# A change to a kernel

A Trainium2 kernel in raw Bass. Each change is traced through the code before it is run; then its result is given, and at the end why.

## The inputs

From the reference program:

~~~python
D_MODEL = 1024
BATCH = 1
SEQ = 256
DEPTH = 2
CHUNK = 64
Q_BLOCK = 128
N_MIXERS = 2
EPS = 1e-6
A_HEADS = 8
A_LAT = 128
IDX_HEADS = 8
IDX_DIM = 64
TOPK_MAX = 256
A_Q_COLS = A_HEADS * A_LAT
A_IN_COLS = A_Q_COLS + A_LAT + IDX_HEADS * IDX_DIM + IDX_DIM + IDX_HEADS
B_HEADS = D_MODEL // 256
B_DK = D_MODEL // B_HEADS
B_DV = 2 * B_DK
B_IN_COLS = 2 * D_MODEL + 2 * (B_HEADS * B_DV)
ROPE_BASE = 10000.0
D_FF = 2816
CONV_W = 3
N_A = (DEPTH + N_MIXERS - 1) // N_MIXERS
N_B = DEPTH // N_MIXERS
DEPTH_2 = 1
D_INNER = 2 * D_MODEL
SSD_HEAD_DIM = 64
SSD_HEADS = D_INNER // SSD_HEAD_DIM
SSD_GROUPS = 4
SSD_HEADS_PER_GROUP = SSD_HEADS // SSD_GROUPS
SSD_STATE = 128
CONV_WIDTH = 4
CHUNK_2 = 128
XBC_WIDTH = D_INNER + 2 * SSD_GROUPS * SSD_STATE
DT_MIN = 0.001
DT_MAX = 0.1
POOL_WINDOWS = (2, 4, 8, 16)
POOL_GROUPS = len(POOL_WINDOWS)
POOL_WIDTH = D_MODEL
POOL_GROUP_WIDTH = POOL_WIDTH // POOL_GROUPS
N_BRANCHES = 2
D_FF_2 = 4 * D_MODEL
N_MOD = 6
NORM_EPS = 1e-5
def setup_inputs(seed=0):
    out = dict(first_inputs(seed))
    for name, value in second_inputs(seed + 1).items():
        if name != "x":
            out[name + "_2"] = value
    return out
def setup_inputs(seed=0):
    import zlib
    import numpy as np
    out = dict(_drawn_inputs(seed))
    spreads = {}
    factors = {'a_q_g': 8.0,
     'a_k_g': 7.49,
     'b_out_g': 5.631,
     'f_conv_b': 4.674,
     'b_ada_2': 3.62,
     'norm_mix_w_2': 2.911,
     'conv_b_2': 36.677,
     'd_skip_2': 156.948,
     'ssd_norm_w_2': 5.224,
     'norm_mlp_w_2': 3.694}
    for name, (base, spread) in spreads.items():
        noise = np.random.default_rng([zlib.crc32(name.encode()), seed]).standard_normal(out[name].shape)
        drawn = base * np.exp(spread * noise) if base else spread * noise
        out[name] = __import__('jax').numpy.asarray(drawn.astype(out[name].dtype))
    for name, factor in factors.items():
        out[name] = (out[name] * factor).astype(out[name].dtype)
    return out
~~~

## The kernel

This version passes the check below. Parts that the changes do not touch are left out, as marked.

~~~python
from contextlib import ExitStack
import numpy as np
import concourse.bass as bass
from concourse import mybir
F32 = mybir.dt.float32
F32R = mybir.dt.float32r
BF16 = mybir.dt.bfloat16
ALU = mybir.AluOpType
ACT = mybir.ActivationFunctionType
AX = mybir.AxisListType
P = 128
SEQ, DM = 256, 1024
NT = DM // P
NB = SEQ // P
FF_PAIRS = 2816 // P
MLP_TILES = 4 * DM // P
# ... lines 17 to 19 left out
EPS_A, EPS_B = 1e-6, 1e-5
# ... lines 21 to 24 left out
RING = 6
SLAB = 8 * P
# ... lines 27 to 29 left out
S_B = S_FFN0 + 3 * FF_PAIRS
S_BOUT = S_B + 12 * HEADS_B
S_FFN1 = S_BOUT + 2 * NT
S_DT = S_FFN1 + 3 * FF_PAIRS
S_GRP = S_DT + 1
S_GATE = S_GRP + 12 * GROUPS
GATES_FIRST = 12
S_POOL = S_GATE + GATES_FIRST
S_MERGE = S_GATE + 2 * NT + 2
# ... lines 39 to 44 stand in the diff
    ("ffn0", 8 * FF_PAIRS), ("ffn1", 8 * FF_PAIRS), ("out_g", 16), ("b_ada", 48), ("mix_w", NT),
    ("grp", 38 * GROUPS), ("dt_bias", 1), ("a_log", 1), ("pool_scale", NT), ("mlp_w", NT), ("final_w", NT),
]
COL, PARAMS = {}, 0
for _name, _w in _widths:
    COL[_name] = PARAMS
    PARAMS += _w
_widths = [("ident", P), ("ones", P), ("halves", 2), ("dup", P), ("cos", SEQ), ("sin", SEQ), ("decay", HEADS_B * SEEN),
           ("admit", SEEN), ("tri", SEEN), ("ramp", 4 * 16)]
# ... lines 54 to 57 left out
def val(base, it=None, step=0):
    return base if it is None else it * step + base
class Steps:
    def __init__(self, eng, sem):
        self.eng, self.sem, self.n, self.it, self.per = eng, sem, 0, None, 0
# ... lines 63 to 67 left out
        self.it, self.per, self.start = it, per, self.n
    def leave(self, turns):
        assert self.n - self.start == self.per, (self.n - self.start, self.per)
        self.n, self.it, self.per = self.start + self.per * turns, None, 0
def build(nc, x, stream, ada, c_rows, params, consts, out):
    ctx = ExitStack()
    with ctx:
# ... lines 75 to 78 left out
        w_raw = sb("w_raw", [P, RING, SLAB])
        w_hi = sb("w_hi", [P, RING, SLAB], F32R)
        w_lo = sb("w_lo", [P, RING, SLAB], F32R)
# ... lines 82 to 84 left out
        b_hi, b_lo = b_both[:, :, 0], b_both[:, :, 1]
        n_both, n_hi, n_lo = b_both[:, NT:2 * NT], b_hi[:, NT:2 * NT], b_lo[:, NT:2 * NT]
# ... lines 87 to 91 left out
        sq = sb("sq", [P, NT, SEQ])
# ... lines 93 to 95 left out
        rs_var, rs_root, rs_t = (sb(f"rs_{n}", [P, 24]) for n in ("var", "root", "t"))
# ... lines 97 to 100 left out
        eps_cols = {EPS_A: eps_col[:, 0:1], EPS_B: eps_col[:, 1:2]}
# ... lines 102 to 104 left out
        ps = ctx.enter_context(nc.psum_tensor("ps", [P, 8, 512], F32))
        top = [0]
        def area(*shape):
            n = int(np.prod(shape))
            piece = arena[:, top[0]:top[0] + n]
            top[0] += n
            assert top[0] <= ARENA, top[0]
            names = " ".join(f"d{i}" for i in range(len(shape)))
            if len(shape) == 1:
                return piece
            return piece.rearrange(f"p ({names}) -> p {names}", **{f"d{i}": s for i, s in enumerate(shape)})
# ... lines 116 to 121 left out
        w_landed = [sem(f"w_landed{i}") for i in range(RING)]
        w_hi_ready, w_lo_ready = sem("w_hi_ready"), sem("w_lo_ready")
        w_used = sem("w_used")
# ... lines 125 to 128 left out
        var_ready, root_ready = sem("var_ready"), sem("root_ready")
        diag_ready, spread_ready, inv_ready = sem("diag_ready"), sem("spread_ready"), sem("inv_ready")
        vec_step, act_step = sem("vec_step"), sem("act_step")
        down_done = sem("down_done")
        RS = [0, 5, 6, 11, 12, 17]
        RS_KEYS, RS_INDEX, RS_Q, RS_Q_LATE, RS_RET, RS_SSD, RS_FINAL = 1, 2, 3, 4, 7, 13, 18
        VARS = [RS[0], RS_KEYS, RS_INDEX, RS_Q, RS_Q_LATE, RS[2], RS_FINAL, RS_FINAL + 1]
# ... lines 136 to 144 left out
        def split_hi(act, s, it=None, ds=0):
            act.wait_ge(w_landed[s % RING], val(16 * (s // RING + 1), it, 16 * ds // RING))
            if s >= RING:
                act.wait_ge(w_used, val(s - RING + 1, it, ds))
            act.activation(w_hi[:, s % RING], w_raw[:, s % RING], ACT.Copy).then_inc(w_hi_ready, 1)
        def split_lo(dve, s, it=None, ds=0):
            dve.wait_ge(w_hi_ready, val(s + 1, it, ds))
            dve.tensor_tensor(w_lo[:, s % RING], w_raw[:, s % RING], w_hi[:, s % RING].bitcast(F32),
                              ALU.subtract).then_inc(w_lo_ready, 1)
        def slab_ready(pe, s, it=None, ds=0):
            pe.wait_ge(w_lo_ready, val(s + 1, it, ds))
        def mm3(pe, o, wh, wl, xh, xl, start, stop, shared=False):
            pe.matmul(o, wh, xh, start=start, stop=False, skip_group_check=shared)
            pe.matmul(o, wh, xl, start=False, stop=False, skip_group_check=shared)
            return pe.matmul(o, wl, xh, start=False, stop=stop, skip_group_check=shared)
        def slab_gemm(pe, s, o, hi, lo, it=None, ds=0, first=True, last=True, each=None):
# ... lines 161 to 167 left out
            mm.then_inc(w_used, 1)
        def two_slabs(pe, s, outs, hi, lo, each):
            slab_ready(pe, s + 1)
            for k in range(NT):
                each(k)
                t = slice(k * P, (k + 1) * P)
                for i, o in enumerate(outs):
                    n = (s + i) % RING
                    mm = mm3(pe, o, w_hi[:, n, t], w_lo[:, n, t], hi[:, k], lo[:, k], k == 0, k == NT - 1)
                    if k == NT - 1:
                        mm.then_inc(w_used, 1)
        def both_slab(pe, s, bank, both, it=None, ds=0, first=True, last=True):
# ... lines 180 to 184 left out
            mm.then_inc(w_used, 1)
        def down_slab(pe, s, hi, lo, first, last, it=None, ds=0, tiles=range(NT)):
            slab_ready(pe, s, it, ds)
            for m in tiles:
# ... lines 189 to 192 left out
                if last and m in (1, 3, 5):
                    mm.then_inc(down_done, 1)
            if m == NT - 1:
                mm.then_inc(w_used, 1)
# ... lines 197 to 211 left out
        def add_squares(dve, i, j, n, base):
            dve.wait_ge(sq_added, base)
            dve.tensor_tensor(sq[:, i:i + n].rearrange("p m t -> p (m t)"), sq[:, i:i + n].rearrange("p m t -> p (m t)"),
                              sq[:, j:j + n].rearrange("p m t -> p (m t)"), ALU.add).then_inc(sq_added, 1)
# ... lines 216 to 226 left out
        def add_four(dve, n, per, it):
            for i, width in enumerate((2, 1)):
                dve.wait_ge(sq_added, val(n + i, it, per))
                dve.tensor_tensor(sq[:, 0:width].rearrange("p m t -> p (m t)"), sq[:, 0:width].rearrange("p m t -> p (m t)"),
                                  sq[:, width:2 * width].rearrange("p m t -> p (m t)"), ALU.add).then_inc(sq_added, 1)
# ... lines 232 to 241 left out
        def act_root(act, r, n):
            act.wait_ge(var_ready, VARS.index(r) + 1)
            act.activation(rs_root[:, 0:n], rs_var[:, 0:n], ACT.Abs_reciprocal_sqrt).then_inc(root_ready, 1)
        def rsqrt(dve, step, r, n, o, done=None):
            dve.wait_ge(root_ready, r + 1)
            step(dve.scalar_tensor_tensor(out=rs_t[:, 0:n], in0=rs_root[:, 0:n], scalar=-0.5, in1=rs_root[:, 0:n],
                                          op0=ALU.mult, op1=ALU.mult))
            step(dve.tensor_tensor(rs_t[:, 0:n], rs_t[:, 0:n], rs_var[:, 0:n], ALU.mult))
            ins = dve.scalar_tensor_tensor(out=o, in0=rs_t[:, 0:n], scalar=1.5, in1=rs_root[:, 0:n],
                                           op0=ALU.add, op1=ALU.mult)
            if done:
                ins.then_inc(done, 1)
            else:
                step(ins)
        def row_root(act, r, sums, at, bank, n, eps, it=None):
            act.wait_ge(sums, at)
            act.activation(row_y, ps[:, bank, 0:SEQ], ACT.Abs_reciprocal_sqrt, bias=eps_cols[eps], scale=1.0 / n).then_inc(root_ready, 1)
        def row_inv(dve, step, r, bank, n, eps, o, done, it=None):
            dve.wait_ge(root_ready, val(r + 1, it, 1))
            step(dve.scalar_tensor_tensor(out=row_t, in0=row_y, scalar=-0.5 / n, in1=row_y, op0=ALU.mult, op1=ALU.mult))
            step(dve.scalar_tensor_tensor(out=row_t, in0=ps[:, bank, 0:SEQ], scalar=n * eps, in1=row_t, op0=ALU.add, op1=ALU.mult))
            dve.scalar_tensor_tensor(out=o, in0=row_t, scalar=1.5, in1=row_y, op0=ALU.add, op1=ALU.mult).then_inc(done, 1)
        def load_root_table(act, v):
            act.activation(table_probe[:, v:v + 1], ones[:, 0:1], ACT.Abs_reciprocal_sqrt).then_inc(act_step, 1)
        def act_inv(act, v):
            act_root(act, RS[v], NB)
            act.wait_ge(spread_ready, 1)
            act.activation(inv[:, :], ps[:, sum_bank(v), SEQ:2 * SEQ], ACT.Copy).then_inc(inv_ready, 1)
# ... lines 270 to 273 left out
        def vec_inv(dve, step, v, eps):
            dve.wait_ge(sum_ready, v + 1)
            dve.tensor_scalar(rs_var[:, 0:NB], token_sums(sum_bank(v)), 1.0 / DM, eps, ALU.mult, ALU.add).then_inc(var_ready, 1)
# ... lines 277 to 279 left out
        def act_prep_pair(act, v, j, g):
            for m in (2 * j, 2 * j + 1):
                if g:
                    act.wait_ge(res_ready, NT * v + m + 1)
                    act.activation(a_hi[:, m], res[:, m], ACT.Copy, scale=pcol(g, m)).then_inc(a_hi_ready, 1)
            act.wait_ge(res_ready, NT * v + 2 * j + 2)
            act.activation(sq[:, 2 * j:2 * j + 2], res[:, 2 * j:2 * j + 2], ACT.Square).then_inc(sq_ready, 2)
        def act_prep(act, v, m, g):
            act.wait_ge(res_ready, NT * v + m + 1)
            act.activation(a_hi[:, m], res[:, m], ACT.Copy, scale=pcol(g, m)).then_inc(a_hi_ready, 1)
            square(act, v, m)
        def square(act, v, m):
            act.wait_ge(res_ready, NT * v + m + 1)
            act.activation(sq[:, m], res[:, m], ACT.Square).then_inc(sq_ready, 1)
# ... lines 294 to 297 left out
        def hi_ahead(act, s, it=None, ds=0):
            if s < SLABS:
                split_hi(act, s, it, ds)
        def lo_ahead(dve, s, it=None, ds=0):
            if s < SLABS:
                split_lo(dve, s, it, ds)
# ... lines 304 to 319 left out
        def out_vec(dve, s0, per, v, g, first_dot):
            for m in range(NT):
# ... lines 322 to 324 left out
                dve.wait_ge(w_used, s0 + per * (m + 1))
                dve.tensor_tensor(res[:, m], res[:, m], ps[:, 4 + (m + 2) % 4, 0:SEQ], ALU.add).then_inc(res_ready, 1)
# ... lines 327 to 348 left out
        def dot(dve, i, o, it=None, loads=0):
            dve.wait_ge(ada_landed[DOT_BUF[i]], val(16 * DOT_LOAD[i], it, 16 * loads))
            dve.tensor_tensor_reduce(ada_raw[:, DOT_BUF[i]], ada_raw[:, DOT_BUF[i]], cond_row, 1.0, 0.0,
                                     ALU.mult, ALU.add, o).then_inc(dot_done, 1)
# ... lines 353 to 533 left out
        def attention_act(act):
# ... lines 535 to 537 left out
            act.activation(table_probe[:, 0:1], eps_col[:, 0:1], ACT.Abs_reciprocal_sqrt).then_inc(act_step, 1)
            act.wait_ge(par_in, 16)
            def high(m):
                act.wait_ge(turned, m // 2 + 1)
                act.activation(a_hi[:, m], x_part(m), ACT.Copy, scale=pcol("mix_g0", m)).then_inc(a_hi_ready, 1)
            def squares(j):
                act.wait_ge(res_ready, 2 * X_PAIRS.index(j) + 2)
                act.activation(sq[:, 2 * j:2 * j + 2], res[:, 2 * j:2 * j + 2], ACT.Square).then_inc(sq_ready, 2)
            def square_and_copy(n):
                act.wait_ge(w_used, n + 1)
                o = ps[:, in_bank(n), 0:SEQ]
                if n == 1:
                    act.activation(key_squares[0:IDX_DIM, 1], o[0:IDX_DIM], ACT.Square).then_inc(key_sq, 1)
                elif n < 6:
                    act.activation(key_squares[:, n], o, ACT.Square).then_inc(key_sq, 1)
                else:
                    if n == 6:
                        act.wait_ge(sum_ready, 1)
                    act.activation(sq[:, n - 6], o, ACT.Square).then_inc(q_sq, 1)
                tile = [c_f, kw_f][n] if n < 2 else qi_f[:, n - 2] if n < 6 else q_f[:, n - 6]
                act.activation(tile, o, ACT.Copy).then_inc(a_out_f, 1)
# ... lines 559 to 593 left out
            act.activation(ki_dup, ps[:, 3, 0:SEQ], ACT.Copy).then_inc(dup_ready, 1)
# ... lines 595 to 613 left out
            def exps(h):
# ... lines 615 to 617 left out
                for b in range(NB):
                    act.activation(prob[:, h % 2, q_part[b]], logit[:, h % 2, q_part[b]], ACT.Exp, bias=low[:, h % 2, b:b + 1],
                                   scale=q_scale[:, b, h:h + 1], accum_out=mass[:, h % 2, b:b + 1]).then_inc(exp_ready, 1)
            def turned_copy(h):
# ... lines 622 to 624 left out
                act.activation(prob_t[:, h % 2], ps[:, 6, 0:SEEN], ACT.Copy).then_inc(prob_t_ready, 1)
            def out_hi(h):
                act.wait_ge(o_ready, h + 1)
                act.activation(b_hi[:, h], ps[:, 7, 0:SEQ], ACT.Copy).then_inc(o_hi_ready, 1)
# ... lines 629 to 806 left out
        f = {n: sem(f"ffn_{n}") for n in ("up_out", "tap", "conv", "gate", "glu", "hi", "operand")}
# ... lines 808 to 844 left out
        def ffn_act(act, L, s0, v, next_gain):
# ... lines 846 to 848 left out
            def tap(p, half, it=None):
# ... lines 850 to 852 left out
                act.activation(conv[:, p % 2, half], up[:, p % 2, half], ACT.Identity, bias=prm(p, 6 + half, it),
                               scale=prm(p, 3 * half + 2, it)).then_inc(f["tap"], 1)
# ... lines 855 to 906 left out
                dve.tensor_tensor(up[:, p % 2, half], ps[:, 6 - 2 * (p % 2) + half, 0:SEQ], inv[:, :], ALU.mult).then_inc(f["up_out"], 1)
# ... lines 908 to 1111 left out
        def retention_vec(dve, step):
# ... lines 1113 to 1121 left out
            def head(h, it=None):
# ... lines 1123 to 1156 left out
                def y_lo(e):
                    dve.wait_ge(y_hi, per_head(e + 1, 4, h, it))
                    o = slice(e, e + 1) if it is None else bass.ds(it * 4 + 4 * h + e, 1)
                    dve.tensor_tensor(b_lo[:, o].rearrange("p a t -> p (a t)"), y_b[:, e],
                                      b_hi[:, o].bitcast(F32).rearrange("p a t -> p (a t)"), ALU.subtract).then_inc(y_operand, 1)
# ... lines 1162 to 1189 left out
        def mod_act(act):
            def gain(m):
                act.wait_ge(res_ready, NT * 4 + m + 1)
                act.activation(gained[:, m], res[:, m], ACT.Copy, scale=eff_scale[:, 0, m:m + 1]).then_inc(gained_ready, 1)
# ... lines 1194 to 1199 left out
            for m in range(NT):
                act.wait_ge(scaled_ready, m + 1)
                act.activation(a_hi[:, m], gained[:, m], ACT.Identity, bias=mix_shift(m)).then_inc(a_hi_ready, 1)
        def mod_vec(dve, step):
# ... lines 1204 to 1210 left out
            def scale(m):
                dve.wait_ge(gained_ready, m + 1)
                dve.tensor_tensor(gained[:, m], gained[:, m], inv[:, :], ALU.mult).then_inc(scaled_ready, 1)
            def low(m):
                dve.wait_ge(a_hi_ready, NT * 4 + m + 1)
                dve.scalar_tensor_tensor(out=a_lo[:, m], in0=gained[:, m], scalar=mix_shift(m), in1=a_hi[:, m].bitcast(F32),
                                         op0=ALU.add, op1=ALU.subtract).then_inc(a_ready, 1)
# ... lines 1218 to 1271 left out
        def ssd_pe(pe):
# ... lines 1273 to 1298 left out
            def tail_sums(g, it):
                pe.wait_ge(sq_added, in_group(ADDED_SSD + 2, 2, g, it))
                pe.matmul(ps[:, 5, 0:SEQ], ones, sq[:, 0], start=True, stop=True).then_inc(ysum_ready, 1)
# ... lines 1302 to 1385 left out
            def pools():
                for a in range(2):
# ... lines 1388 to 1396 left out
                    mm.then_inc(w_used, 1)
# ... lines 1398 to 1430 left out
        def ssd_act(act):
            mod_act(act)
            act.activation(c_hi_wide[:, :, SEQ:SEQ + 2], mlp_shift, ACT.Copy).then_inc(shift_hi, 1)
# ... lines 1434 to 1436 left out
            def tail(j, g, it):
                if j == 1:
                    act.wait_ge(yz_ready, in_group(1, 1, g, it))
                    act.activation(sq[:, 0:4], z_s, ACT.Square).then_inc(ysq_ready, 1)
                if j == 3:
                    row_root(act, RS_SSD + g, ysum_ready, in_group(1, 1, g, it), 5, 512, EPS_B, it)
                if j == 6:
                    act.wait_ge(yn_ready, in_group(1, 1, g, it))
                    o = slice(4 * g, 4 * g + 4) if it is None else bass.ds(it * 4 + 4 * g, 4)
                    act.activation(b_hi[:, o], y_f, ACT.Copy).then_inc(yhi_ready, 1)
            def group(g, it=None):
# ... lines 1448 to 1450 left out
                def used(j):
                    act.wait_ge(w_used, val(S_GRP + GRP * g + j + 1, it, GRP))
# ... lines 1453 to 1455 left out
                def gaps(k):
                    for b in range(NB):
# ... lines 1458 to 1461 left out
                        act.activation(seen[k % 4][:, c], row, ACT.Relu, bias=cum_tok[:, b, h], scale=-1.0).then_inc(first_gaps, 1)
                def exps(k):
# ... lines 1464 to 1467 left out
                    act.activation(seen[k % 4], seen[k % 4], ACT.Exp, scale=-1.0 if k < 2 else 1.0).then_inc(exp_done, 1)
# ... lines 1469 to 1481 left out
                for j in range(GRP):
# ... lines 1483 to 1497 left out
                    if j < 6:
                        act.activation(cv[:, j], ps[:, j % 4, 0:SEQ], ACT.Identity, bias=prm(j, 4), scale=prm(j, 3)).then_inc(tap_done, 1)
                        if j == 0 and not g:
                            act.wait_ge(dt_x_ready, 2)
                            act.activation(dt_e, dt_e, ACT.Exp, scale=-1.0).then_inc(dt_e_ready, 1)
                    elif j < 10:
                        act.activation(z_s[:, j - 6], ps[:, j % 4, 0:SEQ], ACT.Copy).then_inc(z_done, 1)
                    else:
                        o = u_f[:, 2 * g + j - 10] if it is None else u_f[:, bass.ds(it * 2 + 2 * g + j - 10, 1)].rearrange("p a t -> p (a t)")
                        act.activation(o, ps[:, j % 4, 0:SEQ], ACT.Copy).then_inc(u_done, 1)
# ... lines 1508 to 1512 left out
            def pools():
                for a in range(2):
                    hi_ahead(act, S_POOL + a + 4)
                    act.wait_ge(w_used, S_POOL + a + 1)
                    for n in range(4):
                        act.activation(sq[:, 4 * a + n], ps[:, 4 + 2 * a + n // 2, (n % 2) * SEQ:(n % 2 + 1) * SEQ], ACT.Copy,
                                       scale=pcol("pool_scale", 4 * a + n)).then_inc(pw_ready, 1)
                    act.wait_ge(pw_ready, 4 * a + 4)
                    act.activation(c_hi[:, 4 * a:4 * a + 4], sq[:, 4 * a:4 * a + 4], ACT.Copy).then_inc(pw_hi, 1)
            for m in range(2 * NT):
# ... lines 1523 to 1526 left out
                act.wait_ge(w_used, gate_at(m) + 1)
# ... lines 1528 to 1530 left out
                if m - 1 in POOL_AT:
                    g = POOL_AT.index(m - 1)
                    act.wait_ge(pooled_ready, g + 1)
                    act.activation(c_hi[:, 2 * g:2 * g + 2], win_of(g), ACT.Copy).then_inc(pooled_hi, 1)
            def merge_tile(m, it=None):
                for n in range(3):
                    split_hi(act, S_MERGE + 3 * m + n + 4, it, 6)
                if m < NT - 1:
                    act.wait_ge(w_used, val(S_MERGE + 3 * m + 3, it, 6))
# ... lines 1540 to 1544 left out
                act.activation(o, merged[:, m % 2], ACT.Copy).then_inc(merged_hi, 1)
# ... lines 1546 to 1551 left out
            for m in range(NT):
                hi_ahead(act, S_WOUT + m + 4)
                act.wait_ge(res_ready, NT * 5 + m + 1)
                act.activation(c_hi[:, m], res[:, m], ACT.Copy, scale=eff_scale[:, 1, m:m + 1]).then_inc(a_hi_ready, 1)
# ... lines 1556 to 1558 left out
        def ssd_vec(dve, step):
# ... lines 1560 to 1562 left out
            dve.wait_ge(w_used, S_DT + 1)
            dve.tensor_scalar(dt_x[h], ps[h, 4, 0:SEQ], pcol("dt_bias", 0, SSD_HEADS), None, ALU.add).then_inc(dt_x_ready, 1)
# ... lines 1565 to 1573 left out
            def softplus():
# ... lines 1575 to 1585 left out
                dve.scalar_tensor_tensor(out=dt, in0=dt_s, scalar=0.0, in1=dt, op0=ALU.max, op1=ALU.add).then_inc(dt_x_ready, 1)
# ... lines 1587 to 1597 left out
            def tail(j, g, it):
# ... lines 1599 to 1614 left out
                if j == 7:
                    dve.wait_ge(yhi_ready, in_group(1, 1, g, it))
                    o = slice(4 * g, 4 * g + 4) if it is None else bass.ds(it * 4 + 4 * g, 4)
                    dve.tensor_tensor(b_lo[:, o], y_f, b_hi[:, o].bitcast(F32), ALU.subtract).then_inc(yssd_ready, 1)
# ... lines 1619 to 1691 left out
            step(dve.memset(sq[:, NT - 1], 1.0))
            def pool(g):
                u = u_f[:, 2 * g:2 * g + 2]
                cur = u
                if g == GROUPS - 1:
                    w = 2 ** (g + 1)
                    cur, running = win[g % 2], win[(g + 1) % 2]
                    for t in range(2):
                        ins = dve.tensor_tensor_scan(running[:, t], sq[:, NT - 1], u[:, t], 0.0, ALU.mult, ALU.add)
# ... lines 1701 to 1703 left out
                else:
                    for i in range(g + 1):
                        nxt = win[i % 2]
                        dve.tensor_copy(nxt[:, :, 0:2 ** i], cur[:, :, 0:2 ** i])
                        step(dve.tensor_tensor(nxt[:, :, 2 ** i:SEQ], cur[:, :, 2 ** i:SEQ], cur[:, :, 0:SEQ - 2 ** i], ALU.add))
# ... lines 1709 to 1718 left out
            def pools():
                for a in range(2):
                    lo_ahead(dve, S_POOL + a + 3)
                    dve.wait_ge(pw_hi, a + 1)
                    dve.tensor_tensor(c_lo[:, 4 * a:4 * a + 4], sq[:, 4 * a:4 * a + 4], c_hi[:, 4 * a:4 * a + 4].bitcast(F32),
                                      ALU.subtract).then_inc(pw_operand, 4)
            for m in range(2 * NT):
# ... lines 1726 to 1730 left out
                if m:
                    lo_ahead(dve, gate_at(m) + 3)
# ... lines 1733 to 1736 left out
            def merge_tile(m, it=None):
# ... lines 1738 to 1741 left out
                if m < NT - 1:
                    dve.wait_ge(low_parts, val(m + 1, it, 2))
                    for n in range(2):
                        ins = dve.tensor_tensor(part[:, u, n], ps[:, 2 * u + n, 0:SEQ], low_part[:, u, n], ALU.add)
# ... lines 1746 to 1749 left out
                else:
                    dve.wait_ge(w_used, S_MERGE + 3 * m + 3)
# ... lines 1752 to 1755 left out
                dve.tensor_tensor(merged[:, u], part[:, u, 0], part[:, u, 1], ALU.add).then_inc(merged_ready, 1)
# ... lines 1757 to 1770 left out
            for m in range(NT):
                dve.wait_ge(w_used, S_WOUT + m + 1)
                dve.scalar_tensor_tensor(out=res[:, m], in0=ps[:, 4 + (m + 2) % 4, 0:SEQ], scalar=mod[:, 2 * NT + m:2 * NT + m + 1], in1=res[:, m],
                                         op0=ALU.mult, op1=ALU.add).then_inc(res_ready, 1)
                if m < NT - 1:
                    lo_ahead(dve, S_WOUT + m + 3)
                lower(m)
                if m:
                    add_tile(dve, 5, m - 1)
            add_tile(dve, 5, NT - 1)
            lo_ahead(dve, S_WOUT + NT + 2)
        top[0] = 0
        up_m, relu, hidden = area(3, SEQ), area(3, SEQ), area(3, SEQ)
# ... lines 1784 to 1821 stand in the diff
                    mm = pe.transpose(ps[:, r, m * P:(m + 1) * P], res[:, 4 * half + m, b * P:(b + 1) * P], ident)
                mm.then_inc(turned, 1)
            pe.wait_ge(shift_ready, 1)
            pe.wait_ge(res_ready, 6 * NT - 1)
            up_tile(0, each=ready(a_ready, 5 * NT)(pe))
            sum_added(pe, 5)
            for r in range(4):
                turn_res(r)
            up_tile(1)
            up_tile(2)
            pe.wait_ge(res_tok_ready, 4)
            down(0)
            for n in (1, 2):
                up_tile(n + 2)
                down(n)
            with pe.Fori(0, MLP_TURNS - 1) as it:
# ... lines 1838 to 1854 stand in the diff
                if n >= 3:
                    act.wait_ge(hidden_ready, val(n - 2, it, 3))
# ... lines 1857 to 1878 stand in the diff
                for n in range(5, 8):
# ... lines 1880 to 1899 stand in the diff
                dve.tensor_copy(up_shift[:, n % 3:n % 3 + 1], ps[:, 4 + n % 3, SEQ:SEQ + 1]).then_inc(up_out, 1)
            def hidden_of(n, it=None):
                dve.wait_ge(relu_ready, val(n + 1, it, 3))
                if n >= 3:
                    dve.wait_ge(hidden_operand, val(n - 2, it, 3))
                dve.tensor_tensor(hidden[:, n % 3], relu[:, n % 3], relu[:, n % 3], ALU.mult).then_inc(hidden_ready, 1)
            def low(n, it=None):
# ... lines 1907 to 1921 stand in the diff
                for n in range(5, 8):
# ... lines 1923 to 1953 stand in the diff
            sp.dma_start(con[:, 0:P], consts[:, 0:P]).then_inc(small_in, 16)
            x_rows = x.rearrange("(b p) d -> p b d", p=P)
            sp.dma_start(x_tok[:, :, 0:DM // 2], x_rows[:, :, 0:DM // 2]).then_inc(x_in, 16)
            sp.dma_start(x_tok[:, :, DM // 2:DM], x_rows[:, :, DM // 2:DM]).then_inc(x_in_2, 16)
            def source(s):
# ... lines 1959 to 1964 stand in the diff
                if s >= RING:
                    sp.wait_ge(w_lo_ready, val(s - RING + 1, it, ds))
                src = stream[source(s)] if it is None else stream[bass.ds(it * ds + source(s), 1)].rearrange("a p n -> (a p) n")
                sp.dma_start(w_raw[:, slot], src).then_inc(w_landed[slot], 16)
            def load_range(a, b):
                turns = (b - a) // RING
                if turns > 1:
                    with sp.Fori(0, turns) as it:
                        for u in range(RING):
                            load(a + u, it, RING)
                    a += turns * RING
# ... lines 1976 to 1978 left out
            sp.wait_ge(x_in_2, 16)
            load(1)
            sp.dma_start(con[:, P:CC["cos"]], consts[:, P:CC["cos"]]).then_inc(ones_in, 16)
            load_range(2, RING)
            load_range(RING, RING + 2)
            sp.dma_start(const("admit", SEEN), consts[:, CC["admit"]:CC["tri"]]).then_inc(admit_in, 16)
            load_range(RING + 2, S_AOUT)
            sp.dma_start(con[:, CC["cos"]:CC["admit"]], consts[:, CC["cos"]:CC["admit"]]).then_inc(tables_in, 16)
            sp.dma_start(con[:, CC["tri"]:CONSTS], consts[:, CC["tri"]:CONSTS]).then_inc(tables_in, 16)
            sp.dma_start(par[:, COL["ffn0"]:PARAMS], params[:, COL["ffn0"]:PARAMS]).then_inc(par_in_2, 16)
            for h in range(HEADS_A):
                slot = (S_AOUT + h) % RING
                sp.wait_ge(w_lo_ready, S_AOUT + h - RING + 1)
                sp.dma_start(w_raw[:, slot].rearrange("p (m n) -> p m n", m=NT),
                             stream[S_AOUT:S_AOUT + NT, :, h * P:(h + 1) * P].rearrange("m p n -> p m n")).then_inc(w_landed[slot], 16)
# ... lines 1994 to 2006 stand in the diff
            ffn_pe(pe, 0, S_FFN0, 1)
            retention_pe(pe)
            ffn_pe(pe, 1, S_FFN1, 3)
            ssd_pe(pe)
            mlp_pe(pe)
        @block.scalar
        def _(act):
            attention_act(act)
            ffn_act(act, 0, S_FFN0, 1, "mix_g1")
# ... lines 2016 to 2020 left out
        def _(pool):
# ... lines 2022 to 2035 left out
            pool.dma_start(gate_row, row_cols[0:1].broadcast_to((P, DM))).then_inc(rows_landed, 16)
            pool.dma_start(final_row, row_cols[1:2].broadcast_to((P, DM))).then_inc(rows_landed, 16)
# ... lines 2038 to 2056 left out
def _stream(a):
# ... lines 2058 to 2060 left out
    pad = np.zeros((DM, P - IDX_DIM - HEADS_A), w.dtype)
    out += [_tiles(np.concatenate([c, ki, wi, pad, qi, q], axis=1)), _tiles(a["a_w_out"][0])]
    def ffn(i):
        up, down = a["f_w_up"][i], _rows(a["f_w_down"][i])
        pairs = _mix(_tiles(up[:, :2816]), _tiles(up[:, 2816:]))
        for p in range(FF_PAIRS):
            out.append(pairs[2 * p:2 * p + 2])
            if p:
                out.append(down[p - 1:p])
        out.append(down[-1:])
    ffn(0)
    w = a["b_w_in"][0]
    for h in range(HEADS_B):
        out += [_tiles(w[:, 256 * h:256 * (h + 1)]), _tiles(w[:, DM + 256 * h:DM + 256 * (h + 1)]),
                _wide(w[:, 2 * DM + 512 * h:2 * DM + 512 * (h + 1)]), _tiles(w[:, 4 * DM + 512 * h:4 * DM + 512 * (h + 1)])]
    out.append(_tiles(a["b_w_out"][0]))
    ffn(1)
    z, xs, b, c, dt, u, gates = np.split(a["w_in_2"][0], [2048, 4096, 4608, 5120, 5152, 6176], axis=1)
    out.append(_tiles(np.concatenate([dt, np.zeros((DM, P - SSD_HEADS), dt.dtype)], axis=1)))
    for g in range(GROUPS):
        out.append(_tiles(np.concatenate([
# ... lines 2082 to 2085 left out
    out.append(gates[:GATES_FIRST])
    out.append(a["pool_w_2"][0].reshape(2, 2, 2, P, 2, P).transpose(0, 3, 1, 4, 2, 5).reshape(2, P, SLAB))
    out.append(gates[GATES_FIRST:])
# ... lines 2089 to 2091 left out
    out.append(_tiles(a["w_out_2"][0]))
    up, down = _tiles(a["w_up_2"][0]), _rows(a["w_down_2"][0])
    out.append(up[:2])
    for j in range(2, MLP_TILES):
        out += [up[j:j + 1], down[j - 2:j - 1]]
    out.append(down[-2:])
    out = np.concatenate(out)
    assert out.shape[0] == SLABS, out.shape
# ... lines 2100 to 2174 left out
~~~

## The check

Each version is built for the chip and then run in the instruction-level simulator with its race detector on. The run must end, and the outputs must be finite and agree with the reference within bounds. A version can fail by a data race, a semaphore race, a deadlock, NaN or inf, wrong values, a read of memory that it has not written, or a refusal by the build. The simulator fills memory that was never written with NaN and refuses most reads of bytes that still belong to an earlier tile.

## Change 1, to the kernel above

~~~diff
--- before.py
+++ after.py
@@ -39,6 +39,7 @@
 S_WOUT = S_MERGE + 3 * NT
 S_MLP = S_WOUT + NT
 SLABS = S_MLP + 2 * MLP_TILES
+MLP_END = SLABS - 10
 ADA_TILES = 6 * NT
 _widths = [
     ("mix_g0", NT), ("ffn_g0", NT), ("mix_g1", NT), ("ffn_g1", NT), ("q_g", 1), ("k_g", 1), ("iq_g", 1), ("ik_g", 1),
@@ -1784,38 +1785,38 @@
         up_shift = area(4)
         gate_row, final_row = area(DM), area(DM)
         res_tok, result = area(NB, DM), area(NB, DM)
-        sq_sum, inv_end = area(NB, 2), area(NB)
+        sq_sum, inv_end, var_rest = area(5), area(NB), area(2)
+        sq_tok = sq[:, :].rearrange("p m t -> p (m t)").rearrange("p (b d) -> p b d", b=NB)
         row_cols = nc.dram_tensor("row_cols", (2, DM), F32, kind="Internal").ap()
         up_out, relu_ready, hidden_ready, hidden_hi, hidden_operand = (
             sem(n) for n in ("up_out", "relu_ready", "hidden_ready", "hidden_hi", "hidden_operand"))
         res_tok_ready, summed, end_sq, end_inv, end_scaled = (sem(n) for n in ("res_tok_ready", "summed", "end_sq", "end_inv", "end_scaled"))
         half_0_ready, half_1_ready, stored = sem("half_0_ready"), sem("half_1_ready"), sem("stored")
         X_TURNS, ROWS_STORED, ROWS_LANDED = NT // 2, 16, 16 * GROUPS
-        MLP_TURNS = (MLP_TILES - 5) // 3
+        LAST = 6
+        MLP_TURNS = (MLP_TILES - LAST) // 3
+        PIECES = [(0, 0, 512), (0, 512, 1024), (1, 0, 512), (1, 512, 768), (1, 768, 1024)]
         def up_at(n):
-            return S_MLP + (n if n < 2 else 2 * n - 2)
+            return S_MLP + (n if n < 2 else 2 * n - 2 if n < MLP_TILES - 4 else MLP_TILES - 6 + n)
         def down_at(n):
-            return S_MLP + (2 * n + 3 if n < MLP_TILES - 2 else MLP_TILES + n)
+            return S_MLP + (2 * n + 3 if n < MLP_TILES - LAST else MLP_TILES + n)
         def tile_of(n):
-            return 3 if n == MLP_TILES - 1 else n % 3
+            return n % 3 if n < MLP_TILES - 3 else n - MLP_TILES + LAST
         def mlp_pe(pe):
             def up_tile(n, it=None, each=None):
                 slab_gemm(pe, up_at(n), ps[:, 4 + n % 3, 0:SEQ + 2], c_hi_wide, c_lo_wide, it, 6, each=each)
-            def down_block(n, b, it=None):
+            def down_piece(n, b, c0, c1):
                 s, t, o = down_at(n), slice(b * P, (b + 1) * P), tile_of(n)
-                for half in range(2):
-                    w = slice(512 * half, 512 * half + 512)
-                    mm = mm3(pe, ps[:, 2 * b + half, :], b_hi[:, o, t], b_lo[:, o, t], w_hi[:, s % RING, w], w_lo[:, s % RING, w],
-                             n == 0, n == MLP_TILES - 1)
-                    if n == MLP_TILES - 1 and (b, half) != (NB - 1, 1):
-                        mm.then_inc(down_done, 1)
-                if b == NB - 1:
-                    mm.then_inc(w_used, 1)
+                w = slice(c0, c1)
+                return mm3(pe, ps[:, 2 * b + c0 // 512, c0 % 512:c0 % 512 + c1 - c0], b_hi[:, o, t], b_lo[:, o, t],
+                           w_hi[:, s % RING, w], w_lo[:, s % RING, w], n == 0, n == MLP_TILES - 1, shared=c1 - c0 < 512)
             def down(n, it=None):
                 pe.wait_ge(hidden_operand, val(n + 1, it, 3))
                 slab_ready(pe, down_at(n), it, 6)
                 for b in range(NB):
-                    down_block(n, b, it)
+                    for half in range(2):
+                        mm = down_piece(n, b, 512 * half, 512 * half + 512)
+                mm.then_inc(w_used, 1)
             def turn_res(r):
                 b, half = r // 2, r % 2
                 for m in range(4):
@@ -1838,17 +1839,24 @@
                 for n in range(3, 6):
                     up_tile(n + 2, it)
                     down(n, it)
-            for n in range(3 * MLP_TURNS, MLP_TILES - 4):
+            for n in range(3 * MLP_TURNS, MLP_TILES - LAST):
                 up_tile(n + 2)
                 down(n)
-            up_tile(MLP_TILES - 2)
-            up_tile(MLP_TILES - 1)
             for n in range(MLP_TILES - 4, MLP_TILES):
+                up_tile(n)
+            for n in range(MLP_TILES - LAST, MLP_TILES):
                 pe.wait_ge(hidden_operand, n + 1)
                 slab_ready(pe, down_at(n))
-                down_block(n, 0)
-            for n in range(MLP_TILES - 4, MLP_TILES):
-                down_block(n, 1)
+                for piece in PIECES[:2]:
+                    mm = down_piece(n, *piece)
+                    if n == MLP_TILES - 1:
+                        mm.then_inc(down_done, 1)
+            for piece in PIECES[2:4]:
+                for n in range(MLP_TILES - LAST, MLP_TILES):
+                    mm = down_piece(n, *piece)
+                mm.then_inc(down_done, 1)
+            for n in range(MLP_TILES - LAST, MLP_TILES):
+                down_piece(n, *PIECES[4]).then_inc(w_used, 1)
         def mlp_act(act):
             def relu_of(n, it=None):
                 act.wait_ge(up_out, val(n + 1, it, 3))
@@ -1857,22 +1865,25 @@
                 act.activation(relu[:, n % 3], up_m[:, n % 3], ACT.Relu, bias=up_shift[:, n % 3:n % 3 + 1]).then_inc(relu_ready, 1)
             def high(n, it=None):
                 act.wait_ge(hidden_ready, val(n + 1, it, 3))
-                if 3 <= n < MLP_TILES - 1:
+                if 3 <= n < MLP_TILES - 3:
                     act.wait_ge(w_used, val(down_at(n - 3) + 1, it, 6))
                 act.activation(b_hi[:, tile_of(n)], hidden[:, n % 3], ACT.Copy).then_inc(hidden_hi, 1)
             def res_copy(r):
                 act.wait_ge(turned, X_TURNS + r + 1)
                 act.activation(res_tok[:, r // 2, 512 * (r % 2):512 * (r % 2) + 512], ps[:, r, :], ACT.Copy).then_inc(res_tok_ready, 1)
             def tile(n, it=None):
-                hi_ahead(act, up_at(n) + 4, it, 6)
+                ahead = 2 * n - 2 if n < MLP_TILES - 3 else MLP_TILES - 5 + n
+                hi_ahead(act, S_MLP + ahead + 4 if n >= 2 else up_at(n) + 4, it, 6)
                 if n == 0:
                     norm_root(act, 5, EPS_B)
                     for r in range(4):
                         res_copy(r)
                 relu_of(n, it)
-                if n >= 2:
-                    hi_ahead(act, down_at(n - 2) + 4, it, 6)
+                if 2 <= n < MLP_TILES - 3:
+                    hi_ahead(act, S_MLP + ahead + 5, it, 6)
                 high(n, it)
+                if n == MLP_TILES - 1:
+                    hi_ahead(act, SLABS - 1)
             for n in range(5):
                 tile(n)
             with act.Fori(0, MLP_TURNS - 1) as it:
@@ -1880,20 +1891,28 @@
                     tile(n, it)
             for n in range(2 + 3 * MLP_TURNS, MLP_TILES):
                 tile(n)
-            def end_square(b, half):
-                act.wait_ge(summed, 2 * b + half + 1)
-                act.activation(sq[:, 4 * b + 2 * half:4 * b + 2 * half + 2].rearrange("p m t -> p (m t)"), res_tok[:, b, 512 * half:512 * half + 512],
-                               ACT.Square, accum_out=sq_sum[:, b, half:half + 1]).then_inc(end_sq, 1)
-            for b in range(NB):
-                end_square(b, 0)
-                end_square(b, 1)
-                act_root(act, RS_FINAL + b, 1)
-                act.wait_ge(end_scaled, b + 1)
-                act.wait_ge(end_inv, b + 1)
-                act.activation(result[:, b, 0:512], result[:, b, 0:512], ACT.Copy, scale=inv_end[:, b:b + 1]).then_inc(half_0_ready, 1)
+            def end_square(i):
+                b, c0, c1 = PIECES[i]
+                act.wait_ge(summed, i + 1)
+                act.activation(sq_tok[:, b, c0:c1], res_tok[:, b, c0:c1], ACT.Square, accum_out=sq_sum[:, i:i + 1]).then_inc(end_sq, 1)
+            def end_scale(b, c0, c1):
+                act.activation(result[:, b, c0:c1], result[:, b, c0:c1], ACT.Copy, scale=inv_end[:, b:b + 1]).then_inc(half_0_ready, 1)
+            end_square(0)
+            end_square(1)
+            act_root(act, RS_FINAL, 1)
+            act.wait_ge(end_scaled, 1)
+            act.wait_ge(end_inv, 1)
+            end_scale(0, 0, 512)
+            end_square(2)
+            act.wait_ge(var_ready, len(VARS))
+            act.activation(rs_root[:, 0:1], sq_sum[:, 4:5], ACT.Abs_reciprocal_sqrt, bias=var_rest[:, 1:2], scale=1.0 / DM).then_inc(root_ready, 1)
+            act.wait_ge(end_scaled, 2)
+            act.wait_ge(end_inv, 2)
+            end_scale(1, 0, 256)
+            end_scale(1, 256, 512)
         def mlp_vec(dve, step):
             def evict(n, it=None):
-                dve.wait_ge(w_used, val(up_at(n) + (n < MLP_TILES - 1), it, 6))
+                dve.wait_ge(w_used, val(up_at(n) + 1, it, 6))
                 if n >= 3:
                     dve.wait_ge(relu_ready, val(n - 2, it, 3))
                 dve.tensor_tensor(up_m[:, n % 3], ps[:, 4 + n % 3, 0:SEQ], inv[:, :], ALU.mult)
@@ -1907,15 +1926,18 @@
                 dve.wait_ge(hidden_hi, val(n + 1, it, 3))
                 dve.tensor_tensor(b_lo[:, tile_of(n)], hidden[:, n % 3], b_hi[:, tile_of(n)].bitcast(F32), ALU.subtract).then_inc(hidden_operand, 1)
             def tile(n, it=None):
-                lo_ahead(dve, up_at(n) + 3, it, 6)
+                if n < MLP_TILES - 3:
+                    lo_ahead(dve, S_MLP + 2 * n + 1 if n >= 2 else up_at(n) + 3, it, 6)
                 if n == 0:
                     norm_inv(dve, step, 5, EPS_B)
                     dve.wait_ge(inv_ready, 5)
                 evict(n, it)
-                if n >= 2:
-                    lo_ahead(dve, down_at(n - 2) + 3, it, 6)
+                if 2 <= n < MLP_TILES - 3:
+                    lo_ahead(dve, S_MLP + 2 * n + 2, it, 6)
                 hidden_of(n, it)
                 low(n, it)
+                if n == MLP_TILES - 3 or n == MLP_TILES - 2:
+                    lo_ahead(dve, S_MLP + MLP_TILES - 2 + n)
             for n in range(5):
                 tile(n)
             with dve.Fori(0, MLP_TURNS - 1) as it:
@@ -1923,31 +1945,54 @@
                     tile(n, it)
             for n in range(2 + 3 * MLP_TURNS, MLP_TILES):
                 tile(n)
+            for n in range(3):
+                lo_ahead(dve, SLABS - 3 + n)
             dve.wait_ge(rows_landed, ROWS_LANDED + 32)
             dve.wait_ge(res_tok_ready, 4)
-            def end_sum(b, half):
-                w = slice(512 * half, 512 * half + 512)
-                if (b, half) == (NB - 1, 1):
+            def end_sum(i):
+                b, c0, c1 = PIECES[i]
+                if i == 4:
                     dve.wait_ge(w_used, SLABS)
                 else:
-                    dve.wait_ge(down_done, 3 * 3 + 2 * b + half + 1)
-                step(dve.tensor_tensor(result[:, b, w], ps[:, 2 * b + half, :], gate_row[:, w], ALU.mult))
-                dve.tensor_tensor(res_tok[:, b, w], res_tok[:, b, w], result[:, b, w], ALU.add).then_inc(summed, 1)
-            def end_var(b):
-                dve.wait_ge(end_sq, 2 * b + 2)
-                step(dve.tensor_tensor(rs_t[:, 0:1], sq_sum[:, b, 0:1], sq_sum[:, b, 1:2], ALU.add))
-                dve.tensor_scalar(rs_var[:, 0:1], rs_t[:, 0:1], 1.0 / DM, EPS_B, ALU.mult, ALU.add).then_inc(var_ready, 1)
-            for b in range(NB):
-                end_sum(b, 0)
-                end_sum(b, 1)
+                    dve.wait_ge(down_done, 3 * 3 + i + 1)
+                step(dve.tensor_tensor(result[:, b, c0:c1], ps[:, 2 * b + c0 // 512, c0 % 512:c0 % 512 + c1 - c0], gate_row[:, c0:c1], ALU.mult))
+                dve.tensor_tensor(res_tok[:, b, c0:c1], res_tok[:, b, c0:c1], result[:, b, c0:c1], ALU.add).then_inc(summed, 1)
+            def end_weigh(b):
                 dve.wait_ge(summed, 2 * b + 1)
                 dve.tensor_tensor(result[:, b, 0:512], res_tok[:, b, 0:512], final_row[:, 0:512], ALU.mult).then_inc(end_scaled, 1)
-                end_var(b)
-                rsqrt(dve, step, RS_FINAL + b, 1, inv_end[:, b:b + 1], done=end_inv)
-                dve.wait_ge(end_inv, b + 1)
-                dve.wait_ge(summed, 2 * b + 2)
-                dve.scalar_tensor_tensor(out=result[:, b, 512:DM], in0=res_tok[:, b, 512:DM], scalar=inv_end[:, b:b + 1], in1=final_row[:, 512:DM],
+            def end_result(b, c0, c1):
+                dve.scalar_tensor_tensor(out=result[:, b, c0:c1], in0=res_tok[:, b, c0:c1], scalar=inv_end[:, b:b + 1], in1=final_row[:, c0:c1],
                                          op0=ALU.mult, op1=ALU.mult).then_inc(half_1_ready, 1)
+            def end_squares(i):
+                b, c0, c1 = PIECES[i]
+                dve.wait_ge(summed, i + 1)
+                return dve.tensor_tensor_reduce(sq_tok[:, b, c0:c1], res_tok[:, b, c0:c1], res_tok[:, b, c0:c1], 1.0, 0.0,
+                                                ALU.mult, ALU.add, sq_sum[:, i:i + 1])
+            end_sum(0)
+            end_sum(1)
+            end_weigh(0)
+            dve.wait_ge(end_sq, 2)
+            step(dve.tensor_tensor(rs_t[:, 0:1], sq_sum[:, 0:1], sq_sum[:, 1:2], ALU.add))
+            dve.tensor_scalar(rs_var[:, 0:1], rs_t[:, 0:1], 1.0 / DM, EPS_B, ALU.mult, ALU.add).then_inc(var_ready, 1)
+            rsqrt(dve, step, RS_FINAL, 1, inv_end[:, 0:1], done=end_inv)
+            dve.wait_ge(end_inv, 1)
+            dve.wait_ge(summed, 2)
+            end_result(0, 512, DM)
+            end_sum(2)
+            end_weigh(1)
+            dve.wait_ge(end_sq, 3)
+            step(dve.tensor_scalar(var_rest[:, 0:1], sq_sum[:, 2:3], 1.0 / DM, EPS_B, ALU.mult, ALU.add))
+            end_sum(3)
+            step(end_squares(3))
+            step(dve.scalar_tensor_tensor(out=var_rest[:, 1:2], in0=sq_sum[:, 3:4], scalar=1.0 / DM, in1=var_rest[:, 0:1], op0=ALU.mult, op1=ALU.add))
+            end_sum(4)
+            end_squares(4).then_inc(var_ready, 1)
+            dve.wait_ge(var_ready, len(VARS))
+            step(dve.scalar_tensor_tensor(out=rs_var[:, 0:1], in0=sq_sum[:, 4:5], scalar=1.0 / DM, in1=var_rest[:, 1:2], op0=ALU.mult, op1=ALU.add))
+            rsqrt(dve, step, RS_FINAL + 1, 1, inv_end[:, 1:2], done=end_inv)
+            dve.wait_ge(end_inv, 2)
+            end_result(1, 512, 768)
+            end_result(1, 768, DM)
         block = ctx.enter_context(nc.Block())
         @block.sync
         def _(sp):
@@ -1959,6 +2004,9 @@
                 for s0 in (S_FFN0, S_FFN1):
                     if 4 <= s - s0 < 3 * FF_PAIRS - 2:
                         return s - 2 if (s - s0 - 4) % 3 == 2 else s + 1
+                n = s - MLP_END
+                if 0 <= n < 7:
+                    return MLP_END + (2 * n if n < 4 else 2 * n - 7)
                 return s
             def load(s, it=None, ds=0):
                 slot = s % RING
@@ -1994,13 +2042,14 @@
             ends = [S_AOUT + NT]
             for s0 in (S_FFN0, S_FFN1):
                 ends += [s0 + 4, s0 + 3 * FF_PAIRS - 2]
+            ends.append(MLP_END)
             for a, b in zip(ends, ends[1:] + [SLABS]):
                 load_range(a, b)
-            for b, half, done, n in ((0, 0, half_0_ready, 1), (0, 1, half_1_ready, 1), (1, 1, half_1_ready, 2), (1, 0, half_0_ready, 2)):
+            for b, c0, c1, done, n in ((0, 0, 512, half_0_ready, 1), (0, 512, DM, half_1_ready, 1), (1, 0, 256, half_0_ready, 2),
+                                       (1, 512, 768, half_1_ready, 2), (1, 256, 512, half_0_ready, 3), (1, 768, DM, half_1_ready, 3)):
                 sp.wait_ge(done, n)
-                w = slice(512 * half, 512 * half + 512)
-                sp.dma_start(out[b * P:(b + 1) * P, w], result[:, b, w]).then_inc(stored, 16)
-            sp.wait_ge(stored, 16 * 2 * NB)
+                sp.dma_start(out[b * P:(b + 1) * P, c0:c1], result[:, b, c0:c1]).then_inc(stored, 16)
+            sp.wait_ge(stored, 16 * 6)
         @block.tensor
         def _(pe):
             attention_pe(pe)
~~~

### Trace

1. The hunks, in order.
- `MLP_END = SLABS - 10` is added.
- Layout: `sq_sum` becomes 5 columns, `var_rest` and the view `sq_tok` of `sq` are new, `LAST = 6`, `MLP_TURNS`, `PIECES`, and new `up_at`, `down_at`, `tile_of`.
- PE: `down_piece` replaces `down_block`; the last four up tiles run together, then six down slabs by pieces. This touches PSUM banks 0-3 and 4-6, `w_used` and `down_done`.
- ACT: the `hi_ahead` indices, the `high` wait, and the final squares, roots and scales.
- DVE: the `evict` wait, the `lo_ahead` indices, and the final sums.
- SP: `source`, `ends`, and six stores instead of four.

2. Constants. `MLP_TILES` = 32, so `MLP_TURNS` = 26 // 3 = 8. Offsets below are from `S_MLP`. `up_at` gives 0, 1, 2, 4, ..., 52 for tile 27, then 54, 55, 56, 57 for tiles 28-31. `down_at` gives 3, 5, ..., 53 for tile 25, then 58-63 for tiles 26-31. These cover 0..63 once each.

3. Does the load permutation agree? The stream holds at 54..63: up28, down26, up29, down27, up30, down28, up31, down29, down30, down31. `source` maps n = 0..6 to 0, 2, 4, 6, 1, 3, 5, so slabs 54..60 get up28, up29, up30, up31, down26, down27, down28. Slabs 61-63 stay down29-31. This matches step 2. The last range has ten slabs, so `turns` is 1 and no Fori opens over the permuted part.

4. Order of the splits. ACT: tile 2 gives 6 and 7, tile 28 (`ahead` 54) gives 58 and 59, tile 29 gives 60, tile 30 gives 61, tile 31 gives 62 and then `SLABS - 1` = 63. DVE: tile 27 gives 55 and 56, tile 28 gives 57 and 58, tile 29 ends with 59, tile 30 with 60, and the tail does 61-63. Both are in sequence, so the counts in `w_hi_ready` and `w_lo_ready` keep naming the right slab.

5. Deadlock? `split_hi` of 63 needs 58 used slabs, which up31 supplies before any down of the tail. Slabs 58-63 fill six different slots of `RING = 6`. `hi(59)` needs 54, supplied by down25, whose `hidden_operand` 26 comes from tile 25. PE's up28-31 need low parts 54-57, split by the start of DVE tile 28. No cycle appears.

6. `b_hi` tiles: 26, 27, 28 go to 2, 0, 1 and 29, 30, 31 to 3, 4, 5, all distinct. `high(28)` waits `w_used` of `down_at(25) + 1` = 54, which frees tile 1. `hidden[n % 3]` is reused only after `hidden_operand` n - 2. The operand tiles are sound.

7. PSUM banks of the up tiles: `ps[:, 4 + n % 3, 0:SEQ + 2]`. In the steady part up(n+3) follows down(n), and `down` waits `hidden_operand` n + 1, so `evict(n)` is over. The last down before the burst is down(25), which proves eviction only through tile 25.
 - up28 uses bank 5, previously tile 25: covered.
 - up29 uses bank 6, previously tile 26. Its `slab_ready` needs `split_lo(55)`, at the start of DVE tile 27. By then `hidden_of(26)` has waited `relu_ready`, which follows `up_out` of tile 26: covered.
 - up30 uses bank 4, previously tile 27. It needs `split_lo(56)`, queued behind `evict(27)` on DVE. The Trainium skill describes VectorE as a strict FIFO, and the existing `up_out` on the `tensor_copy` already covers the unsignalled `tensor_tensor` before it.

8. up31 uses bank 4 + 31 % 3 = 5, the bank of tile 28. What makes it wait for `evict(28)`? Its slab is 57, so it waits `w_lo_ready` for `split_lo(57)`. DVE tile 28 begins with `lo_ahead(dve, S_MLP + 2 * n + 1 ...)` = 57, and only afterwards calls `evict(n, it)`. The increment PE needs therefore comes before the read that empties bank 5.

9. Could another edge hold up31? The burst is `for n in range(MLP_TILES - 4, MLP_TILES): up_tile(n)`, with no `hidden_operand` wait and no `each`. `split_hi(57)` runs in ACT tile 27 and needs only 52 used slabs. `evict(28)` waits `w_used` 55 and posts `up_out` 29, which PE does not wait for before up31. The body of `slab_gemm` is partly left out, but its arguments carry no eviction count. In the old code up31 sat at offset 60, whose low part was split after `evict(29)`; moving it to 57 lost that cover. So PE's write of bank 5 by up31 and DVE's read of bank 5 by `evict(28)` are unordered.

10. Tail pieces. `down_done` stands at 9; pieces 0 and 1 bring 10 and 11 at tile 31, pieces 2 and 3 bring 12 and 13, and `end_sum(i)` waits 10 + i. Piece 4 posts six `w_used`, reaching `SLABS`. Start flags are set only at n = 0 with full banks, so splitting bank 3 does not clear bits.

11. Bank 3 while it is read: `end_sum(3)` reads `ps[:, 3, 0:256]` after `down_done` 13, while PE goes straight on to piece 4, writing `ps[:, 3, 256:512]`. Are disjoint columns enough? By the Trainium skill's PSUM page, a TensorE write and a VectorE read in one bank and quadrant collide even at disjoint columns. No line orders `end_sum(3)` against the six piece-4 groups. This is a second conflict, later in the program.

12. Final normalisation. `var_ready` reaches 7 at the first `tensor_scalar` and 8 at `end_squares(4)`, matching `len(VARS)`. ACT reads `sq_sum[:, 4:5]` and `var_rest[:, 1:2]` after 8, both written. `root_ready` goes to 19 and 20 as `rsqrt` expects. `rs_var` is rewritten only after root 19 was seen. `sq_tok` views 8 * 256 = 2 * 1024 columns, and ACT and DVE use disjoint parts. The results stay correctly weighted.

13. Stores: `half_0_ready` counts block 0, then columns 0:256, then 256:512; `half_1_ready` counts 512:DM of block 0, then 512:768, then 768:DM. The six stores wait on matching counts and `16 * 6` closes them.

14. Weighing. Indices, counts and arithmetic agree. The first fault met is up31 overwriting bank 5 with no order against `evict(28)`; the missing order does not depend on timing, though whether values are damaged does. The bank 3 overlap follows. Both are unordered PSUM accesses, so the forecast is a race report rather than wrong numbers or a hang.

Verdict before the run: it fails with a data race (chance of passing: 9 in 100).

### Result

The version failed with a data race.

~~~text
PsumBankConflict: PSUM bank conflict (core 0): PE WRITE(ps) and the earlier DVE READ(ps) both use PSUM bank 5, partitions 0-31, and nothing orders them: the earlier instruction is DVE instruction #1717 and engine PE is only synchronized with DVE instructions through #1715.
Prior Instruction I-11831 : DVE TensorCopy out=[dt.float32@arena_set+2305:[[9180, 128], [1, 1]]] in=[dt.float32@ps_set+2816:[[4096, 128], [1, 1]]]  update:S[up_out]++1
Current Instruction I-6254 :  PE Matmult wait:S[w_lo_ready]>=375 out=[dt.float32@ps_set+2560:[[4096, 128], [1, 258]]] in=[dt.float32r@c_both_set:[[4352, 128], [1, 258]], dt.float32r@w_hi_set+2048:[[6144, 128], [1, 128]]] start_tensor_calc=True stop_tensor_calc=False tile_size=(128, 128) tile_position=(0, 0) 
~~~

## Trying a fix

Steps 8 and 9 found it: `w_lo_ready>=375` is slab 374, up31; #1717 is `evict(28)`'s `tensor_copy`, while #1715 reaches only `split_lo(57)`. PE needs `up_out` 29. Step 11's bank 3 overlap is mended too, by moving piece 4 to bank 7 throughout.

~~~diff
--- before.py
+++ after.py
@@ -1797,4 +1797,6 @@
         MLP_TURNS = (MLP_TILES - LAST) // 3
         PIECES = [(0, 0, 512), (0, 512, 1024), (1, 0, 512), (1, 512, 768), (1, 768, 1024)]
+        def piece_sum(b, c0, c1):
+            return ps[:, 7 if c0 == 768 else 2 * b + c0 // 512, 0:c1 - c0]
         def up_at(n):
             return S_MLP + (n if n < 2 else 2 * n - 2 if n < MLP_TILES - 4 else MLP_TILES - 6 + n)
@@ -1809,12 +1811,11 @@
                 s, t, o = down_at(n), slice(b * P, (b + 1) * P), tile_of(n)
                 w = slice(c0, c1)
-                return mm3(pe, ps[:, 2 * b + c0 // 512, c0 % 512:c0 % 512 + c1 - c0], b_hi[:, o, t], b_lo[:, o, t],
-                           w_hi[:, s % RING, w], w_lo[:, s % RING, w], n == 0, n == MLP_TILES - 1, shared=c1 - c0 < 512)
+                return mm3(pe, piece_sum(b, c0, c1), b_hi[:, o, t], b_lo[:, o, t],
+                           w_hi[:, s % RING, w], w_lo[:, s % RING, w], n == 0, n == MLP_TILES - 1)
             def down(n, it=None):
                 pe.wait_ge(hidden_operand, val(n + 1, it, 3))
                 slab_ready(pe, down_at(n), it, 6)
-                for b in range(NB):
-                    for half in range(2):
-                        mm = down_piece(n, b, 512 * half, 512 * half + 512)
+                for piece in PIECES:
+                    mm = down_piece(n, *piece)
                 mm.then_inc(w_used, 1)
             def turn_res(r):
@@ -1844,4 +1845,5 @@
                 down(n)
             for n in range(MLP_TILES - 4, MLP_TILES):
+                pe.wait_ge(up_out, n - 2)
                 up_tile(n)
             for n in range(MLP_TILES - LAST, MLP_TILES):
@@ -1956,5 +1958,5 @@
                 else:
                     dve.wait_ge(down_done, 3 * 3 + i + 1)
-                step(dve.tensor_tensor(result[:, b, c0:c1], ps[:, 2 * b + c0 // 512, c0 % 512:c0 % 512 + c1 - c0], gate_row[:, c0:c1], ALU.mult))
+                step(dve.tensor_tensor(result[:, b, c0:c1], piece_sum(b, c0, c1), gate_row[:, c0:c1], ALU.mult))
                 dve.tensor_tensor(res_tok[:, b, c0:c1], res_tok[:, b, c0:c1], result[:, b, c0:c1], ALU.add).then_inc(summed, 1)
             def end_weigh(b):
~~~

Each burst tile now waits for its bank's previous `evict`; `evict(28)` needs only up28 and earlier work, so no cycle forms. Piece 4 accumulates in bank 7 from n = 0, so `end_sum(3)` reads bank 3 alone. Before `down(0)`, `hidden_operand` follows the earlier DVE and ACT reads, likely including bank 7's. The per-slab `w_used` count is unchanged. The remaining risk is a hidden fault in the new final normalisation. Chance of passing: 83 in 100.

The patched version passed the check.

The pass confirms the forecast; the patched version was not run on a chip. The burst wait cures the reported fault: the read must finish before up31 writes. It gives up the overlap of up31 with `evict(28)`; for tiles 28-30 the wait repeats an order already there. The bank 7 hunk was not tested alone; each `down` now issues 15 matmuls instead of 12. The reads of bank 7 by the `S_WOUT` sums at m = 1 and 5 come before the first `hidden_operand` increment in DVE's order; which bank `sum_bank(5)` names is on a left-out line.

## Why change 1 failed

The deciding rule is in the check's message and in the Trainium skill's PSUM page: a TensorE write and a VectorE read of one bank and quadrant need an order. In the original kernel up31 sat at offset 60, and slab 60 was split after `evict(29)`, which protected bank 5.

A chip could be harmed too (not run): the PSUM page gives `PSUM_COLLISION` with wrong reads if the two accesses overlap, and tile 28's sums could be overwritten before they are read.

The trace in hindsight. The forecast was right, and steps 8 and 9 decided it. The result settles the doubt over the left-out body of `slab_gemm`: the printed matmul is synchronized only through #1715. The second fault, step 11's bank 3 overlap between `end_sum(3)` and piece 4, was not reported in the failing run. The patched version does not have it: `piece_sum` puts the piece at column 768 in bank 7, for both the matmuls and `end_sum`.

To carry over. When slabs are renumbered or matmul tiles are grouped, find for each reused PSUM bank the wait that proves its last read is over. A weight-ready count proves that only if its increment comes after that read.
